# A change to a kernel

A Trainium2 kernel in Tile. Each change is traced through the code before it is run; then its result is given, and at the end why.

## The inputs

From the reference program:

~~~python
D_MODEL = 1024
BATCH = 1
SEQ = 1024
DEPTH = 1
N_ATT_HEADS = 4
ATT_DK = 64
ATT_DV = 2 * ATT_DK
ATT_QK_W = N_ATT_HEADS * 2 * ATT_DK
ATT_V_W = N_ATT_HEADS * ATT_DV
Q_BLOCK = 128
CHUNK = 128
SGU_GROUPS = 4
SGU_GROUP_DIM = 128
SGU_W = SGU_GROUPS * SGU_GROUP_DIM
IN_W = 2 * ATT_QK_W + ATT_V_W + 2 * SGU_W
BRANCH_W = ATT_V_W + SGU_W
N_EXPERTS = 16
CAP_FACTOR = 2
D_FF_EXPERT = 2048
EPS = 1e-6
kernel_name = "hybrid_diffattn_sgu_ec_moe_encoder"
_drawn_inputs = setup_inputs
def setup_inputs(seed: int = 0) -> dict:
    key = jax.random.key(seed)
    ks = jax.random.split(key, 24)
    f32 = jnp.float32
    L, D = DEPTH, D_MODEL
    nrm = lambda k, shape, scale: jax.random.normal(k, shape, f32) * scale
    return {
        "x": jax.random.normal(ks[0], (BATCH, SEQ, D), f32),
        "norm_mix_g": 1.0 + nrm(ks[1], (L, D), 0.02),
        "w_in": nrm(ks[2], (L, D, IN_W), D ** -0.5),
        "w_gate": nrm(ks[3], (L, D, 2 * D), D ** -0.5),
        "b_gate": nrm(ks[4], (L, 2 * D), 0.02),
        "lam_q1": nrm(ks[5], (L, ATT_DK), 0.1),
        "lam_k1": nrm(ks[6], (L, ATT_DK), 0.1),
        "lam_q2": nrm(ks[7], (L, ATT_DK), 0.1),
        "lam_k2": nrm(ks[8], (L, ATT_DK), 0.1),
        "subln_g": 1.0 + nrm(ks[9], (L, ATT_DV), 0.02),
        "sgu_ln_g": 1.0 + nrm(ks[10], (L, SGU_W), 0.02),
        "sgu_ln_b": nrm(ks[11], (L, SGU_W), 0.02),
        "sgu_w": nrm(ks[12], (L, SGU_GROUPS, CHUNK, CHUNK), CHUNK ** -0.5),
        "sgu_b": 1.0 + nrm(ks[13], (L, SGU_GROUPS, CHUNK), 0.02),
        "w_branch": nrm(ks[14], (L, BRANCH_W, D), (BRANCH_W // 2) ** -0.5),
        "w_out": nrm(ks[15], (L, D, D), D ** -0.5),
        "norm_ffn_g": 1.0 + nrm(ks[16], (L, D), 0.02),
        "w_router": nrm(ks[17], (L, D, N_EXPERTS), D ** -0.5),
        "w_e_gate": nrm(ks[18], (L, N_EXPERTS, D, D_FF_EXPERT), D ** -0.5),
        "w_e_up": nrm(ks[19], (L, N_EXPERTS, D, D_FF_EXPERT), D ** -0.5),
        "w_e_down": nrm(ks[20], (L, N_EXPERTS, D_FF_EXPERT, D), D_FF_EXPERT ** -0.5),
        "final_norm_g": 1.0 + nrm(ks[21], (D,), 0.02),
    }
def setup_inputs(seed=0):
    import zlib
    import numpy as np
    out = dict(_drawn_inputs(seed))
    spreads = {}
    factors = {'b_gate': 8.0,
     'lam_q1': 8.0,
     'lam_k2': 3.091,
     'subln_g': 5.011,
     'sgu_ln_g': 6.726,
     'sgu_ln_b': 7.367,
     'sgu_b': 7.644,
     'norm_ffn_g': 4.49,
     'final_norm_g': 2.749}
    for name, (base, spread) in spreads.items():
        noise = np.random.default_rng([zlib.crc32(name.encode()), seed]).standard_normal(out[name].shape)
        drawn = base * np.exp(spread * noise) if base else spread * noise
        out[name] = __import__('jax').numpy.asarray(drawn.astype(out[name].dtype))
    for name, factor in factors.items():
        out[name] = (out[name] * factor).astype(out[name].dtype)
    return out
~~~

## The kernel

This version passes the check below.

~~~python
import math
from contextlib import ExitStack
import concourse.bass as bass
import concourse.tile as tile
from concourse import mybir
from concourse._compat import with_exitstack
F32 = mybir.dt.float32
F32R = mybir.dt.float32r
BF = mybir.dt.bfloat16
I32 = mybir.dt.int32
AF = mybir.ActivationFunctionType
OP = mybir.AluOpType
AX = mybir.AxisListType
S, D = 1024, 1024
H = 4
E, CAP = 16, 128
EPS = 1e-6
LAMBDA_INIT = 0.2
NSLOT = 30
NEXTRA = 16
POOLC = 512
GSA = (2,) * 10 + (3,) * 3 + (4,) * 3
FILL = (0, 2, 2, 2) + (1, 1, 0, 1) * 7 + (1, 1, 1, 1)
PU, PS_, PG, PV, PQK, PBS, PBA, PO = 0, 4, 8, 24, 28, 36, 40, 44
NPRE = 52
def slope(h):
    return 2.0 ** (-8.0 * (h + 1) / H)
def f32(ap):
    return ap.bitcast(F32)
@with_exitstack
def block_kernel(ctx, tc, x, wpre, wexp, cols, rows, sguw, out):
    nc = tc.nc
    ctx.enter_context(tc.manual_schedule())
    cst = ctx.enter_context(tc.tile_pool(name="cst", bufs=1))
    big = ctx.enter_context(tc.tile_pool(name="big", bufs=1))
    sml = ctx.enter_context(tc.tile_pool(name="sml", bufs=2))
    ext = ExitStack()
    extra = {"pool": ext.enter_context(tc.tile_pool(name="ext0", bufs=1))}
    psp = ctx.enter_context(tc.tile_pool(name="psp", bufs=1, space=bass.MemoryType.PSUM))
    drm = ctx.enter_context(tc.tile_pool(name="drm", bufs=1, space=bass.MemoryType.DRAM))
    def slot(shape, dt, name):
        return big.tile(shape, dt, name=name, tag="s", bufs=NSLOT)
    def slot2(shape, dt, name):
        return extra["pool"].tile(shape, dt, name=name, tag="s2", bufs=NEXTRA)
    def slot3(shape, dt, name):
        return extra["mid"].tile(shape, dt, name=name, tag="s3", bufs=8)
    def pbig(name, shape=(128, 1024)):
        return psp.tile(list(shape), F32, name=name, tag="P", bufs=3)
    def psml(name, shape=(128, 512)):
        return psp.tile(list(shape), F32, name=name, tag="t", bufs=2)
    mm = nc.tensor.matmul
    raw, hi, lo = {}, {}, {}
    state = {"load": 0, "split": 0, "live2": 0}
    where = {0: False, 1: False}
    NPIECE = NPRE + E * 48
    order, place = [], {}
    for j in range(E * 4 + 1):
        if j < E * 4:
            place["gu", j] = NPRE + len(order)
            order += [j * 12 + k for k in range(8)]
        if j > 0:
            place["down", j - 1] = NPRE + len(order)
            order += [(j - 1) * 12 + 8 + k for k in range(4)]
    def load(i):
        in2 = i >= NPRE and state["live2"] < NEXTRA
        state["live2"] += in2
        where[i] = in2
        t = (slot2 if in2 else slot3 if PBS <= i < PBA else slot)([128, 1024], F32, "raw")
        src = wpre[i] if i < NPRE else wexp[order[i - NPRE]]
        nc.sync.dma_start(t, src)
        raw[i] = t
    def split(i):
        new = slot3 if PBS <= i < PBA else slot
        h = new([128, 1024], F32R, "whi")
        l = new([128, 1024], F32R, "wlo")
        r = raw.pop(i)
        nc.scalar.activation(h, r, AF.Copy)
        nc.vector.tensor_sub(l, r, f32(h))
        hi[i], lo[i] = h, l
        state["live2"] -= where.pop(i)
    def advance(i, sa, ra, end=NPIECE):
        while state["load"] <= min(i + ra, end - 1):
            load(state["load"])
            state["load"] += 1
        while state["split"] <= min(i + sa, end - 1):
            split(state["split"])
            state["split"] += 1
    def stream(i, sa, room):
        while state["split"] <= min(i + sa, NPIECE - 1):
            if state["load"] == state["split"]:
                load(state["load"])
                state["load"] += 1
            split(state["split"])
            state["split"] += 1
        while state["load"] < NPIECE and state["load"] - state["split"] + 2 * (state["split"] - i) < room:
            load(state["load"])
            state["load"] += 1
    def take(i):
        return hi.pop(i), lo.pop(i)
    colt = cst.tile([128, 33 + 128], F32, name="colt")
    nc.gpsimd.dma_start(colt, cols)
    g_mix, b_gate, g_sub, g_ffn = colt[:, 0:8], colt[:, 8:24], colt[:, 24:25], colt[:, 25:33]
    w_r = colt[:, 33:161].rearrange("p (k e) -> p k e", k=8)
    ramp = cst.tile([128, 128], F32, name="ramp")
    nc.gpsimd.iota(ramp, pattern=[[1, 128]], base=0, channel_multiplier=-1,
                   allow_small_or_imprecise_dtypes=True)
    ident = cst.tile([128, 128], F32, name="ident")
    nc.vector.tensor_scalar(ident, ramp, 0.0, None, op0=OP.is_equal)
    tri = cst.tile([128, 128], BF, name="tri")
    nc.vector.tensor_scalar(tri, ramp, 0.0, None, op0=OP.is_ge)
    ones_b = cst.tile([128, 128], BF, name="ones_b")
    nc.vector.memset(ones_b, 1.0)
    ones_f = cst.tile([128, 128], F32, name="ones_f")
    nc.vector.memset(ones_f, 1.0)
    slots_f = cst.tile([128, 128], F32, name="slots_f")
    nc.gpsimd.iota(slots_f, pattern=[[1, 128]], base=1, channel_multiplier=0,
                   allow_small_or_imprecise_dtypes=True)
    tabs = cst.tile([128, 1920], F32, name="tabs")
    nc.gpsimd.iota(tabs, pattern=[[1, 1920]], base=-896, channel_multiplier=-1,
                   allow_small_or_imprecise_dtypes=True)
    stat = cst.tile([128, 8, 8], F32, name="stat")
    acc_d = drm.tile([S, D], F32, name="acc_d")
    h2_d = drm.tile([S, D], F32, name="h2_d")
    gate_d = drm.tile([16, 128, 1024], F32, name="gate_d")
    stk_d = drm.tile([15, 128, 1024], F32R, name="stk_d")
    def bcast_row(t, lo_, n):
        nc.gpsimd.dma_start(t, bass.AP(tensor=rows.tensor, offset=rows.offset + lo_, ap=[[0, 128], [1, n]]))
    def rstd_of(dst, ssq, n, eng=None):
        nc.vector.tensor_scalar(dst, ssq, 1.0 / n, EPS, op0=OP.mult, op1=OP.add)
        nc.vector.reciprocal(dst, dst)
        nc.scalar.activation(dst, dst, AF.Sqrt)
    xt = []
    for t in range(8):
        v = slot([128, 1024], F32, "x")
        nc.sync.dma_start(v, x[t * 128:(t + 1) * 128, :])
        xt.append(v)
        if t == 3:
            load(0)
            load(1)
            state["load"] = 2
    hT = [(slot2([128, 1024], F32R, "hTh"), slot2([128, 1024], F32R, "hTl")) for _ in range(8)]
    def norm_x(n):
        for t in range(4 * n, 4 * n + 4):
            j = slot([128, 1024], F32, "junk")
            nc.scalar.activation(j, xt[t], AF.Square, accum_out=stat[:, 0, t:t + 1])
            rstd_of(stat[:, 1, t:t + 1], stat[:, 0, t:t + 1], D)
            nc.vector.tensor_scalar(xt[t], xt[t], stat[:, 1, t:t + 1], None, op0=OP.mult)
    def turn_x(n, k):
        p = psml("pT")
        for j in range(4):
            nc.tensor.transpose(p[:, j * 128:(j + 1) * 128], xt[4 * n + j][:, k * 128:(k + 1) * 128], ident)
        h_, l_ = hT[k][0][:, n * 512:(n + 1) * 512], hT[k][1][:, n * 512:(n + 1) * 512]
        nc.scalar.activation(h_, p, AF.Copy, scale=g_mix[:, k:k + 1])
        nc.vector.scalar_tensor_tensor(l_, p, g_mix[:, k:k + 1], f32(h_), op0=OP.mult, op1=OP.subtract)
    def gemm_k(p, w, n, k):
        ks, ns = slice(k * 128, (k + 1) * 128), slice(n * 512, (n + 1) * 512)
        (wh, wl), (rhh, rhl) = w, hT[k]
        mm(p[:, ns], wh[:, ks], rhh[:, ns], start=(k == 0), stop=False)
        mm(p[:, ns], wh[:, ks], rhl[:, ns], start=False, stop=False)
        mm(p[:, ns], wl[:, ks], rhh[:, ns], start=False, stop=(k == 7))
    def gemm_t(p, w):
        (wh, wl) = w
        for k in range(8):
            ks = slice(k * 128, (k + 1) * 128)
            rhh, rhl = hT[k]
            for a, b, first, last in ((wh, rhh, k == 0, False), (wh, rhl, False, False),
                                      (wl, rhh, False, k == 7)):
                for n in range(2):
                    mm(p[:, n * 512:(n + 1) * 512], a[:, ks], b[:, n * 512:(n + 1) * 512], start=first, stop=last)
    def gemm_n(p, lhs, ws):
        for k in range(8):
            lh, ll = lhs(k)
            wh, wl = ws[k // 2]
            wh, wl = wh[:, (k % 2) * 512:(k % 2 + 1) * 512], wl[:, (k % 2) * 512:(k % 2 + 1) * 512]
            mm(p, lh, wh, start=(k == 0), stop=False)
            mm(p, lh, wl, start=False, stop=False)
            mm(p, ll, wh, start=False, stop=(k == 7))
    norm_x(0)
    advance(PU, 0, 1)
    uT = []
    def u_out(p):
        u = slot([128, 1024], F32, "uT")
        nc.scalar.activation(u, p, AF.Gelu)
        uT.append(u)
    pu0, pu1 = pbig("pu"), pbig("pu")
    w0 = take(PU)
    for k in range(8):
        turn_x(0, k)
        if k == 2:
            advance(PU, 1, 1)
        if k > 0:
            gemm_k(pu0, w0, 0, k - 1)
    gemm_k(pu0, w0, 0, 7)
    w1 = take(PU + 1)
    norm_x(1)
    for k in range(8):
        gemm_k(pu1, w1, 0, k)
    for k in range(9):
        if k < 8:
            turn_x(1, k)
        if k > 0:
            gemm_k(pu0, w0, 1, k - 1)
            gemm_k(pu1, w1, 1, k - 1)
        if k == 4:
            advance(PU + 2, 0, 4)
    lng = slot([128, 2, 512], F32, "lng")
    bcast_row(lng, 0, 1024)
    sgub = slot([128, 768], F32, "sgub")
    bcast_row(sgub, 1024, 768)
    swt = slot([128, 4, 128], F32, "swt")
    nc.gpsimd.dma_start(swt, sguw)
    xt = w0 = w1 = None
    for b in range(2, 4):
        advance(PU + b, b - 1, b + 2)
        p = pbig("pu")
        gemm_t(p, take(PU + b))
        if b == 2:
            u_out(pu0)
            u_out(pu1)
        u_out(p)
    pu0 = pu1 = None
    def col_tok(t):
        return lambda k: (hT[k][0][:, t * 128:(t + 1) * 128], hT[k][1][:, t * 128:(t + 1) * 128])
    advance(PS_, 3, 5)
    ws = [take(PS_ + j) for j in range(4)]
    sn = []
    for t in range(8):
        p = psml("psn") if t % 2 else pbig("psn", (128, 512))
        v = slot([128, 512], F32, "sn")
        gemm_n(p, col_tok(t), ws)
        nc.scalar.activation(v, p, AF.Gelu, accum_out=stat[:, 2, t:t + 1])
        nc.vector.tensor_scalar(stat[:, 3, t:t + 1], stat[:, 2, t:t + 1], -1.0 / 512, None, op0=OP.mult)
        nc.vector.tensor_scalar(v, v, stat[:, 3, t:t + 1], None, op0=OP.add)
        jk = slot([128, 512], F32, "junk")
        nc.scalar.activation(jk, v, AF.Square, accum_out=stat[:, 4, t:t + 1])
        sn.append(v)
        if t >= 4:
            advance(PG, min(t - 4, 2), 4)
    ws = None
    rstd_of(stat[:, 5, :], stat[:, 4, :], 512)
    def norm_s(t):
        nc.vector.scalar_tensor_tensor(sn[t], sn[t], stat[:, 5, t:t + 1], lng[:, 0], op0=OP.mult, op1=OP.mult)
        nc.vector.tensor_add(sn[t], sn[t], lng[:, 1])
    lam = cst.tile([128, 4], F32, name="lam")
    lj = cst.tile([128, 64], F32, name="lj")
    for j in range(2):
        o = 512 + 128 * j
        nc.vector.scalar_tensor_tensor(lj, sgub[:, o:o + 64], 1.0, sgub[:, o + 64:o + 128], op0=OP.mult,
                                       op1=OP.mult, accum_out=lam[:, j:j + 1])
    def gate_block(b):
        advance(PG + b, GSA[b], GSA[b] + 3)
        p = pbig("pg")
        gemm_t(p, take(PG + b))
        g = slot([128, 1024], F32, "gst")
        nc.scalar.activation(g, p, AF.Sigmoid, bias=b_gate[:, b:b + 1])
        nc.gpsimd.dma_start(gate_d[b], g)
    bT = uT
    def spatial(g):
        p = pbig("pz")
        for c in range(8):
            mm(p[:, c * 128:(c + 1) * 128], sn[c][:, g * 128:(g + 1) * 128], swt[:, g, :], start=True, stop=True)
        z = slot([128, 8, 128], F32, "z")
        nc.vector.tensor_tensor(z, p.rearrange("p (c t) -> p c t", c=8),
                                sgub[:, None, g * 128:(g + 1) * 128].to_broadcast([128, 8, 128]), op=OP.add)
        nc.vector.tensor_mul(uT[g], uT[g], z.rearrange("p c t -> p (c t)"))
    for b in range(16):
        gate_block(b)
        if b < 2:
            for t in range(4 * b, 4 * b + 4):
                norm_s(t)
        if b == 2:
            nc.scalar.activation(tabs, tabs, AF.Abs)
            nc.scalar.activation(tabs, tabs, AF.Copy, scale=-1.0)
        if 2 <= b < 6:
            spatial(b - 2)
    sn = None
    nc.scalar.activation(lam[:, 0:2], lam[:, 0:2], AF.Exp)
    nc.vector.tensor_sub(lam[:, 2:3], lam[:, 1:2], lam[:, 0:1])
    nc.vector.tensor_scalar(lam[:, 2:3], lam[:, 2:3], -LAMBDA_INIT, None, op0=OP.add)
    advance(PV, 3, 6)
    ws = [take(PV + j) for j in range(4)]
    vv = [(slot([128, 8, 128], F32R, "vh"), slot([128, 8, 128], F32R, "vl")) for _ in range(H)]
    for tp in range(4):
        if tp:
            advance(PQK - 1, 1 if tp < 3 else 2, 4, PBS)
        p = pbig("pv")
        for j in range(2):
            gemm_n(p[:, j * 512:(j + 1) * 512], col_tok(2 * tp + j), ws)
        pr = p.rearrange("p (a h d) -> p a h d", a=2, h=H)
        for h, (vh, vl) in enumerate(vv):
            nc.scalar.activation(vh[:, 2 * tp:2 * tp + 2], pr[:, :, h], AF.Copy)
            nc.vector.tensor_sub(vl[:, 2 * tp:2 * tp + 2], pr[:, :, h], f32(vh[:, 2 * tp:2 * tp + 2]))
    ws = None
    bhl = []
    def split_b(g):
        bh, bl = slot([128, 1024], F32R, "bh"), slot([128, 1024], F32R, "bl")
        nc.scalar.activation(bh, bT[g], AF.Copy)
        nc.vector.tensor_sub(bl, bT[g], f32(bh))
        bT[g] = None
        bhl.append((bh, bl))
    stk = {}
    for pos, h in enumerate(reversed(range(H))):
        Q = [slot([128, 1024], F32R, f"Q{c}") for c in range(2)]
        K = [slot([128, 1024], F32R, f"K{c}") for c in range(2)]
        LQ = slot([128, 1024], F32R, "LQ")
        LK = slot([128, 1024], F32R, "LK")
        for j, (dst, lw, sc) in enumerate(((Q, LQ, 0.125 / slope(h)), (K, LK, 1.0))):
            advance(PQK + 2 * pos + j, 1, 3, PBS)
            p = pbig("pqk")
            gemm_t(p, take(PQK + 2 * pos + j))
            for c in range(2):
                r, o = slice(64 * c, 64 * c + 64), slice(64 - 64 * c, 128 - 64 * c)
                nc.scalar.activation(dst[c][r], p[r], AF.Copy, scale=sc)
                nc.vector.scalar_tensor_tensor(lw[r], p[r], sc, f32(dst[c][r]), op0=OP.mult, op1=OP.subtract)
                nc.gpsimd.dma_start(dst[c][o], dst[c][r] if j == 0 else lw[r])
        st = [Q[0], Q[1], K[0], K[1], LQ]
        if h >= 1:
            for j in range(5):
                nc.gpsimd.dma_start(stk_d[(h - 1) * 5 + j], st[j])
        else:
            stk[h] = st
        split_b(pos)
    hT = None
    ext.close()
    att = ExitStack()
    attp = extra["mid"] = att.enter_context(tc.tile_pool(name="attp", bufs=1))
    oT = []
    steps = [(h, qt) for h in range(H) for qt in range(8)]
    PR, AA, AT, ZZ = {}, {}, {}, {}
    ssq = cst.tile([128, 32], F32, name="ssq")
    zall = cst.tile([128, 2, 32], F32, name="zall")
    def scores(i):
        h, qt = steps[i]
        Q0, Q1, K0, K1, LQ = stk[h]
        PR[i] = []
        for c, (Qc, Kc) in enumerate(((Q0, K0), (Q1, K1))):
            p = pbig("pS")
            r = slice(64 * c, 64 * c + 64)
            qs = slice(qt * 128, qt * 128 + 128)
            for n in range(2):
                ns = slice(n * 512, n * 512 + 512)
                mm(p[:, ns], Qc[:, qs], Kc[:, ns], start=True, stop=False)
                mm(p[:, ns], LQ[r, qs], Kc[r, ns], start=False, stop=True)
            PR[i].append(p)
        if qt == 7:
            stk.pop(h)
    def biasmax(i, c):
        h, qt = steps[i]
        if c == 0:
            ZZ[i] = sml.tile([128, 8], F32, name="zz", bufs=4)
        s = slot([128, 1024], F32, "sc")
        nc.vector.tensor_tensor_reduce(s, PR[i][c], tabs[:, 896 - qt * 128:1920 - qt * 128], -slope(h), 3.0e38,
                                       op0=OP.add, op1=OP.min, accum_out=ZZ[i][:, c:c + 1])
        PR[i][c] = s
    def expo(i, c):
        s = PR[i][c]
        nc.scalar.activation(s, s, AF.Exp, bias=ZZ[i][:, c:c + 1], scale=-1.0, accum_out=zall[:, c, i:i + 1])
    def weight(i):
        zz = ZZ.pop(i)
        p0, p1 = PR.pop(i)
        nc.vector.reciprocal(zz[:, 2:3], zall[:, 1, i:i + 1])
        nc.vector.scalar_tensor_tensor(zz[:, 3:4], zz[:, 2:3], zall[:, 0, i:i + 1], lam[:, 2:3], op0=OP.mult,
                                       op1=OP.mult)
        a, b = slice(0, POOLC), slice(POOLC, 1024)
        nc.gpsimd.tensor_tensor(p1[:, a], p1[:, a], zz[:, 3:4].to_broadcast([128, POOLC]), op=OP.mult)
        nc.gpsimd.tensor_tensor(p0[:, a], p0[:, a], p1[:, a], op=OP.add)
        nc.vector.scalar_tensor_tensor(p0[:, b], p1[:, b], zz[:, 3:4], p0[:, b], op0=OP.mult, op1=OP.add)
        AA[i] = p0
    def turn(i):
        a = AA[i]
        p = pbig("pA", (128, 8, 128))
        for k in range(8):
            nc.tensor.transpose(p[:, k, :], a[:, k * 128:(k + 1) * 128], ident)
        AA[i] = p
    def a_hi(i):
        qt = steps[i][1]
        if qt % 2 == 0:
            AT[0] = attp.tile([128, 8, 256], F32R, name="aTh", bufs=2)
            AT[1] = attp.tile([128, 8, 256], F32R, name="aTl", bufs=2)
        q2 = (qt % 2) * 128
        nc.scalar.activation(AT[0][:, :, q2:q2 + 128], AA[i], AF.Copy)
    def a_lo(i):
        h, qt = steps[i]
        q2 = (qt % 2) * 128
        nc.vector.tensor_sub(AT[1][:, :, q2:q2 + 128], AA.pop(i), f32(AT[0][:, :, q2:q2 + 128]))
        if qt % 2 == 1:
            for part in range(2):
                todo.append((h, qt // 2, AT[0], AT[1], part))
    todo = []
    OA = {}
    def av():
        if not todo:
            return
        h, g, th, tl, part = todo.pop(0)
        if part == 0 and g % 2 == 0:
            if g == 0:
                oT.append(slot([128, 1024], F32, "oT"))
            OA[0] = psml("pO")
        p = OA[0][:, (g % 2) * 256:(g % 2 + 1) * 256]
        vh, vl = vv[h]
        for k in range(4 * part, 4 * part + 4):
            mm(p, vh[:, k, :], th[:, k, :], start=(k == 0), stop=False)
            mm(p, vl[:, k, :], th[:, k, :], start=False, stop=False)
            mm(p, vh[:, k, :], tl[:, k, :], start=False, stop=(k == 7))
        if part == 1:
            nc.scalar.activation(oT[h][:, g * 256:g * 256 + 256], p, AF.Copy)
            if g == 3:
                vv[h] = None
    def gate_in(b):
        g = (slot3 if mids[0] else slot)([128, 1024], F32, "gin")
        nc.sync.dma_start(g, gate_d[b])
        return g
    late = []
    mids = [True]
    def finish(m, ns, p, dt):
        nc.vector.tensor_mul(m[:, ns], m[:, ns], p)
        if ns.stop == 1024:
            nc.sync.dma_start(gate_d[8 + dt], m)
    def branch_b():
        for dt in range(8):
            if dt % 2 == 0:
                w = take(PBS + dt // 2)
            m = gate_in(8 + dt)
            for n in range(2):
                ns = slice(n * 512, n * 512 + 512)
                p = psml("pys")
                for k in range(4):
                    o = (dt % 2) * 512 + k * 128
                    for c, (x_, y_) in enumerate(((0, 0), (0, 1), (1, 0))):
                        mm(p, w[x_][:, o:o + 128], bhl[k][y_][:, ns], start=(k == 0 and c == 0),
                           stop=(k == 3 and c == 2))
                    if k == 1:
                        yield
                late.append((finish, m, ns, p, dt))
                if dt % 2 and n == 0:
                    late.append((advance, PBS + dt // 2 + 1, 0, 1))
                yield
    g_sub8 = cst.tile([128, 1], F32, name="g_sub8")
    nc.vector.tensor_scalar(g_sub8, g_sub, 1.0 - LAMBDA_INIT, None, op0=OP.mult)
    zinv = cst.tile([128, 32], F32, name="zinv")
    ahl = []
    def squares(h):
        sq = slot([128, 1024], F32, "sq")
        nc.scalar.activation(sq, oT[h], AF.Square)
        return sq
    def sumsq(hs, sqs):
        p = pbig("pq", (128, 32))
        for h, sq in zip(hs, sqs):
            for j in range(8):
                mm(p[:, h * 8 + j:h * 8 + j + 1], sq[:, j * 128:(j + 1) * 128], ones_f[:, 0:1], start=True,
                   stop=True)
        c = slice(8 * hs[0], 8 * hs[-1] + 8)
        nc.vector.reciprocal(zinv[:, c], zall[:, 0, c])
        nc.vector.tensor_tensor(ssq[:, c], p[:, c], zinv[:, c], op=OP.mult)
        nc.vector.tensor_mul(ssq[:, c], ssq[:, c], zinv[:, c])
        rstd_of(ssq[:, c], ssq[:, c], 128)
        nc.vector.tensor_mul(ssq[:, c], ssq[:, c], zinv[:, c])
    def subln(h):
        ah, al = slot([128, 1024], F32R, "ah"), slot([128, 1024], F32R, "al")
        sq = slot([128, 1024], F32, "sq")
        p = pbig("pss")
        for j in range(8):
            c = h * 8 + j
            nc.tensor.transpose(p[:, j * 128:(j + 1) * 128], ssq[:, c:c + 1].to_broadcast([128, 128]), ident)
        nc.vector.scalar_tensor_tensor(sq, oT[h], g_sub8, p, op0=OP.mult, op1=OP.mult)
        nc.scalar.activation(ah, sq, AF.Copy)
        nc.vector.tensor_sub(al, sq, f32(ah))
        oT[h] = None
        ahl.append((ah, al))
    n = len(steps)
    advance(PBS - 1, 0, 2)
    fill = branch_b()
    SQ = {}
    for i in range(-1, n + 3):
        if i + 1 < n:
            h, qt = steps[i + 1]
            if h < 3 and qt < 5:
                stk.setdefault(h + 1, []).append(slot([128, 1024], F32R, f"ST{qt}"))
                nc.gpsimd.dma_start(stk[h + 1][qt], stk_d[h * 5 + qt])
            scores(i + 1)
        if 0 < i <= n:
            turn(i - 1)
            a_hi(i - 1)
        av()
        for _ in range(FILL[i + 1]):
            next(fill, None)
        if i + 1 < n:
            biasmax(i + 1, 0)
            expo(i + 1, 0)
        if 0 <= i < n:
            weight(i)
        if i + 1 < n:
            biasmax(i + 1, 1)
            expo(i + 1, 1)
        if 0 < i <= n:
            a_lo(i - 1)
        if i == -1:
            late.append((advance, PBS, 0, 1))
        while late:
            f, *args = late.pop(0)
            f(*args)
        if 28 <= i < 31:
            SQ[i - 28] = squares(i - 28)
        if i == 31:
            sumsq(range(3), [SQ.pop(h) for h in range(3)])
        if 32 <= i < 35:
            subln(i - 32)
    vv = None
    sq = squares(3)
    for _ in range(4):
        next(fill, None)
    sumsq((3,), (sq,))
    for _ in fill:
        pass
    while late:
        f, *args = late.pop(0)
        f(*args)
    bT = uT = bhl = None
    mids[0] = False
    att.close()
    moe = ExitStack()
    extra["pool"] = moe.enter_context(tc.tile_pool(name="ext1", bufs=1))
    mT = [(slot2([128, 8, 128], F32R, "mh"), slot2([128, 8, 128], F32R, "ml")) for _ in range(8)]
    state["live2"] = 16
    def branch_a(p, w, dt, ks):
        for k in ks:
            o = (dt % 2) * 512 + k * 128
            for c, (x_, y_) in enumerate(((0, 0), (0, 1), (1, 0))):
                for n in range(2):
                    ns = slice(n * 512, n * 512 + 512)
                    mm(p[:, ns], w[x_][:, o:o + 128], ahl[k][y_][:, ns], start=(k == 0 and c == 0),
                       stop=(k == 3 and c == 2))
    P = {}
    for dt in range(8):
        if dt % 2 == 0:
            advance(PBA + dt // 2, 1, 3)
            w = take(PBA + dt // 2)
        ga, gb = gate_in(dt), gate_in(8 + dt)
        if dt == 0:
            P[0], P[1] = pbig("pya"), pbig("pya")
            branch_a(P[0], w, 0, range(3))
            branch_a(P[1], w, 1, range(3))
            subln(3)
        if dt > 1:
            P[dt] = pbig("pya")
            branch_a(P[dt], w, dt, range(4))
        else:
            branch_a(P[dt], w, dt, (3,))
        nc.vector.tensor_mul(ga, ga, P.pop(dt))
        nc.vector.tensor_add(ga, ga, gb)
        for t, (mh, ml) in enumerate(mT):
            nc.scalar.activation(mh[:, dt, :], ga[:, t * 128:(t + 1) * 128], AF.Copy)
            nc.vector.tensor_sub(ml[:, dt, :], ga[:, t * 128:(t + 1) * 128], f32(mh[:, dt, :]))
    ahl = oT = None
    gfb = slot([128, 1024], F32, "gfb")
    bcast_row(gfb, 1792, 1024)
    wr = cst.tile([128, 8, 16], F32, name="wr")
    nc.vector.tensor_tensor(wr, w_r, g_ffn[:, :, None].to_broadcast([128, 8, 16]), op=OP.mult)
    advance(PO, 7, 7)
    wo = [take(PO + k) for k in range(8)]
    def prefetch(n):
        for _ in range(n):
            load(state["load"])
            state["load"] += 1
    aff = cst.tile([128, 8, 16], F32, name="aff")
    theta = cst.tile([16, 1], F32, name="theta")
    def sort_steps(t):
        pt = psml("paT", (16, 128))
        nc.tensor.transpose(pt, aff[:, t, :], ident)
        cur = sml.tile([16, 128], F32, name="row", bufs=2)
        nc.vector.tensor_scalar(cur, pt, 1.0 if t == 0 else -1.0, None, op0=OP.mult)
        dst = sml.tile([16, 128], F32, name="srt", bufs=4)
        for r in range(16):
            yield
            nc.vector.max(dst[:, 8 * r:8 * r + 8], cur)
            if r < 15:
                yield
                nx = sml.tile([16, 128], F32, name="srw", bufs=4)
                nc.vector.match_replace(nx, dst[:, 8 * r:8 * r + 8], cur, -3.0e38)
                cur = nx
        SRT[t] = dst
    def merge_steps(t):
        m = sml.tile([16, 128], F32, name="bit", bufs=4)
        yield
        nc.vector.scalar_tensor_tensor(m, SRT.pop(t), -1.0, SRT.pop("top"), op0=OP.mult, op1=OP.max)
        d = 64 if t < 7 else 0
        while d:
            nx = sml.tile([16, 128], F32, name="bit", bufs=4)
            a = m.rearrange("p (b two d) -> p b two d", two=2, d=d)
            b = nx.rearrange("p (b two d) -> p b two d", two=2, d=d)
            yield
            nc.vector.tensor_tensor(b[:, :, 0], a[:, :, 0], a[:, :, 1], op=OP.max)
            yield
            nc.vector.tensor_tensor(b[:, :, 1], a[:, :, 0], a[:, :, 1], op=OP.min)
            m = nx
            d //= 2
        SRT["top"] = m
    SRT = {}
    def weave(*gens):
        gens = list(gens)
        while gens:
            for g in list(gens):
                if next(g, gens) is gens:
                    gens.remove(g)
    def some(g, n):
        for _ in range(n):
            next(g, None)
    X2, RS = {}, {}
    def out_mm(t, hooks):
        xr = slot([128, 1024], F32, "xr")
        nc.sync.dma_start(xr, x[t * 128:(t + 1) * 128, :])
        p = pbig("po")
        mh, ml = mT[t]
        for k in range(8):
            if k in hooks:
                hooks[k]()
            wh, wl = wo[k]
            for a, b, f, l in ((mh, wh, k == 0, False), (mh, wl, False, False), (ml, wh, False, k == 7)):
                for n in range(2):
                    mm(p[:, n * 512:(n + 1) * 512], a[:, k, :], b[:, n * 512:(n + 1) * 512], start=f, stop=l)
        state["live2"] -= 2
        prefetch(2)
        X2[t] = xr, p
    def add_x(t):
        xr, p = X2[t]
        nc.vector.tensor_add(xr, xr, p)
        nc.gpsimd.dma_start(acc_d[t * 128:t * 128 + 128, :], xr)
        X2[t] = xr
    RT = {}
    def route_a(t):
        xr = X2[t]
        xT = slot([128, 8, 128], F32, "xT")
        pt = pbig("pxT", (128, 8, 128))
        for k in range(8):
            nc.tensor.transpose(pt[:, k, :], xr[:, k * 128:(k + 1) * 128], ident)
        h2 = slot([128, 1024], F32, "h2")
        rs = sml.tile([128, 8], F32, name="rs", bufs=3)
        nc.scalar.activation(h2, xr, AF.Square, accum_out=rs[:, 0:1])
        nc.scalar.activation(xT, pt, AF.Copy)
        rstd_of(rs[:, 1:2], rs[:, 0:1], D)
        nc.gpsimd.tensor_tensor(h2, xr, rs[:, 1:2].to_broadcast([128, 1024]), op=OP.mult)
        nc.gpsimd.tensor_tensor(h2, h2, gfb, op=OP.mult)
        nc.gpsimd.dma_start(h2_d[t * 128:t * 128 + 128, :], h2)
        RT[t] = xT, rs
    def route_b(t):
        xT, rs = RT.pop(t)
        pl = psml("pl", (128, 16))
        for k in range(8):
            mm(pl, xT[:, k, :], wr[:, k, :], start=(k == 0), stop=(k == 7))
        nc.vector.tensor_reduce(rs[:, 2:3], pl, axis=AX.X, op=OP.max)
        nc.vector.scalar_tensor_tensor(rs[:, 3:4], rs[:, 2:3], -1.0, rs[:, 1:2], op0=OP.mult, op1=OP.mult)
        nc.scalar.activation(aff[:, t, :], pl, AF.Exp, bias=rs[:, 3:4], scale=rs[:, 1:2], accum_out=rs[:, 4:5])
        nc.vector.reciprocal(rs[:, 5:6], rs[:, 4:5])
        nc.vector.tensor_scalar(aff[:, t, :], aff[:, t, :], rs[:, 5:6], None, op0=OP.mult)
    sorts = {}
    def start_sort(t):
        sorts[t] = sort_steps(t)
        some(sorts[t], 1)
        if t == 1:
            SRT["top"] = SRT.pop(0)
    for t in range(8):
        hooks = {}
        if t >= 2:
            hooks[1] = lambda: start_sort(t - 2)
        if t >= 1:
            hooks[4] = lambda: route_a(t - 1)
        out_mm(t, hooks)
        if t >= 2:
            weave(*([sorts.pop(t - 2)] + ([merge_steps(t - 3)] if t >= 4 else [])))
        if t >= 1:
            route_b(t - 1)
        add_x(t)
    start_sort(6)
    route_a(7)
    s6, m5 = sorts.pop(6), merge_steps(5)
    for _ in range(8):
        some(s6, 1)
        some(m5, 1)
    route_b(7)
    some(s6, 2)
    some(m5, 2)
    start_sort(7)
    weave(s6, m5, sorts.pop(7))
    weave(merge_steps(6))
    weave(merge_steps(7))
    nc.vector.tensor_reduce(theta, SRT["top"], axis=AX.X, op=OP.min)
    mT = wo = None
    prefetch(18)
    pth = psml("pth", (128, 16))
    nc.tensor.transpose(pth, theta.to_broadcast([16, 128]), ident[:16, :16])
    thb = cst.tile([128, 16], F32, name="thb")
    nc.vector.tensor_copy(thb, pth)
    thbb = thb[:, None, :].to_broadcast([128, 8, 16])
    gt = cst.tile([128, 8, 16], BF, name="gt")
    eq = cst.tile([128, 8, 16], BF, name="eq")
    nc.vector.tensor_tensor(eq, aff, thbb, op=OP.is_equal)
    nc.vector.tensor_tensor(gt, aff, thbb, op=OP.is_gt)
    def prefix(p, m, last):
        mm(p, tri, m, start=True, stop=False)
        for t in range(1, 8):
            mm(p[:, t:, :], ones_b, m[:, t - 1:t, :].to_broadcast([128, 8 - t, 16]), start=False,
               stop=last and t == 7)
    pc = psml("pc", (128, 8, 16))
    prefix(pc, eq, False)
    for t in range(8):
        mm(pc, ones_b, gt[:, t:t + 1, :].to_broadcast([128, 8, 16]), start=False, stop=(t == 7))
    sel = cst.tile([128, 8, 16], BF, name="sel")
    nc.vector.scalar_tensor_tensor(sel, pc, float(CAP), eq, op0=OP.is_le, op1=OP.mult)
    nc.vector.tensor_add(sel, sel, gt)
    pc2 = psml("pc2", (128, 8, 16))
    prefix(pc2, sel, True)
    slotm = cst.tile([128, 8, 16], F32, name="slotm")
    nc.vector.tensor_tensor(slotm, pc2, sel, op=OP.mult)
    aux = cst.tile([128, 8, 16, 5], BF, name="aux")
    tmp = cst.tile([128, 8, 16], F32, name="auxt")
    nc.gpsimd.iota(aux[:, :, :, 0], pattern=[[1, 8], [0, 16]], base=0, channel_multiplier=0,
                   allow_small_or_imprecise_dtypes=True)
    nc.gpsimd.iota(aux[:, :, :, 1], pattern=[[0, 8], [0, 16]], base=0, channel_multiplier=1,
                   allow_small_or_imprecise_dtypes=True)
    nc.vector.tensor_copy(aux[:, :, :, 2], aff)
    nc.vector.tensor_tensor(tmp, aff, aux[:, :, :, 2], op=OP.subtract)
    nc.vector.tensor_copy(aux[:, :, :, 3], tmp)
    nc.vector.tensor_tensor(aux[:, :, :, 4], tmp, aux[:, :, :, 3], op=OP.subtract)
    IDX, GV, XS, XT, HT, GU = {}, {}, {}, {}, {}, {}
    def prep(e):
        oh = slot([128, 8, 128], BF, "oh")
        nc.vector.tensor_tensor(oh, slots_f[:, None, :].to_broadcast([128, 8, 128]),
                                slotm[:, :, e:e + 1].to_broadcast([128, 8, 128]), op=OP.is_equal)
        pa = psml("pa", (128, 8))
        for t in range(8):
            mm(pa[:, 0:5], oh[:, t, :], aux[:, t, e, :], start=(t == 0), stop=(t == 7))
        ax = sml.tile([128, 8], F32, name="ax", bufs=3)
        nc.vector.tensor_copy(ax[:, 0:5], pa[:, 0:5])
        idx = sml.tile([128, 1], I32, name="idx", bufs=3)
        nc.vector.scalar_tensor_tensor(idx, ax[:, 0:1], 128.0, ax[:, 1:2], op0=OP.mult, op1=OP.add)
        nc.vector.tensor_add(ax[:, 5:6], ax[:, 2:3], ax[:, 3:4])
        nc.vector.tensor_add(ax[:, 6:7], ax[:, 5:6], ax[:, 4:5])
        xs = slot([128, 1024], F32, "xs")
        nc.gpsimd.indirect_dma_start(out=xs, out_offset=None, in_=h2_d[:, :],
                                     in_offset=bass.IndirectOffsetOnAxis(ap=idx[:, :1], axis=0))
        IDX[e], GV[e], XS[e] = idx, ax[:, 6:7], xs
    def xst(e):
        xh, xl = slot([128, 8, 128], F32R, "xh"), slot([128, 8, 128], F32R, "xl")
        for j in range(2):
            pt = psml("pxs", (128, 4, 128))
            for k in range(4):
                nc.tensor.transpose(pt[:, k, :], XS[e][:, (4 * j + k) * 128:(4 * j + k + 1) * 128], ident)
            js = slice(4 * j, 4 * j + 4)
            nc.scalar.activation(xh[:, js], pt, AF.Copy)
            nc.vector.tensor_sub(xl[:, js], pt, f32(xh[:, js]))
        XS.pop(e)
        XT[e] = (xh, xl)
    MSA, ROOM = 4, 33
    def gu(e, q, mid):
        xh, xl = XT[e]
        p = pbig("pgu")
        base = place["gu", e * 4 + q]
        for k in range(8):
            if k == 4:
                mid()
            stream(base + k, MSA, ROOM)
            wh, wl = take(base + k)
            for a, b, f, l in ((xh, wh, k == 0, False), (xh, wl, False, False), (xl, wh, False, k == 7)):
                for n in range(2):
                    mm(p[:, n * 512:(n + 1) * 512], a[:, k, :], b[:, n * 512:(n + 1) * 512], start=f, stop=l)
        hh = slot([128, 2, 512], F32, "hh")
        nc.scalar.activation(hh[:, 0], p[:, 0:512], AF.Silu)
        nc.vector.tensor_mul(hh[:, 1], hh[:, 0], p[:, 512:1024])
        HT[e, q] = hh
    Y = {}
    def turn_h(e, q):
        hh = HT[e, q]
        pt = psml("pht", (128, 4, 128))
        for f in range(4):
            nc.tensor.transpose(pt[:, f, :], hh[:, 1, f * 128:(f + 1) * 128], ident)
        ht = slot([128, 2, 4, 128], F32R, "ht")
        nc.scalar.activation(ht[:, 0], pt, AF.Copy)
        nc.vector.tensor_sub(ht[:, 1], pt, f32(ht[:, 0]))
        HT[e, q] = ht
    def down(e, q):
        ht = HT.pop((e, q))
        if q == 0:
            Y[e] = pbig("py")
        p = Y[e]
        base = place["down", e * 4 + q]
        for f in range(4):
            stream(base + f, MSA, ROOM)
            wh, wl = take(base + f)
            st, en = q == 0 and f == 0, q == 3 and f == 3
            for a, b, s_, l in ((0, wh, st, False), (0, wl, False, False), (1, wh, False, en)):
                for n in range(2):
                    mm(p[:, n * 512:(n + 1) * 512], ht[:, a, f, :], b[:, n * 512:(n + 1) * 512],
                       start=s_, stop=l)
        if q == 3 and e == E - 1:
            y = slot([128, 1024], F32, "y")
            j = slot([128, 1024], F32, "fj")
            nc.vector.scalar_tensor_tensor(y, p, GV[e], LAST[0], op0=OP.mult, op1=OP.add)
            rs = sml.tile([128, 8], F32, name="rs", bufs=3)
            nc.scalar.activation(j, y, AF.Square, accum_out=rs[:, 0:1])
            rstd_of(rs[:, 1:2], rs[:, 0:1], D)
            nc.vector.scalar_tensor_tensor(j, y, rs[:, 1:2], LAST[1], op0=OP.mult, op1=OP.mult)
            nc.gpsimd.indirect_dma_start(out=out[:, :], out_offset=bass.IndirectOffsetOnAxis(
                ap=IDX[e][:, :1], axis=0), in_=j, in_offset=None)
        elif q == 3:
            y = slot([128, 1024], F32, "y")
            nc.scalar.activation(y, p, AF.Copy, scale=GV[e])
            nc.gpsimd.indirect_dma_start(out=acc_d[:, :], out_offset=bass.IndirectOffsetOnAxis(
                ap=IDX[e][:, :1], axis=0), in_=y, in_offset=None, compute_op=OP.add)
            Y.pop(e)
    LAST = []
    def finals_in():
        gn = slot([128, 1024], F32, "gn")
        bcast_row(gn, 2816, 1024)
        own = slot([128, 1024], F32, "own")
        nc.gpsimd.indirect_dma_start(out=own, out_offset=None, in_=acc_d[:, :],
                                     in_offset=bass.IndirectOffsetOnAxis(ap=IDX[E - 1][:, :1], axis=0))
        LAST.extend((own, gn))
        for t in range(8):
            v = slot([128, 1024], F32, "fx")
            nc.sync.dma_start(v, acc_d[t * 128:(t + 1) * 128, :])
            LAST.append(v)
    def finals_out():
        rs = cst.tile([128, 2, 8], F32, name="rsf")
        fx, gn = LAST[2:], LAST[1]
        for t in range(8):
            j = slot([128, 1024], F32, "fj")
            nc.scalar.activation(j, fx[t], AF.Square, accum_out=rs[:, 0, t:t + 1])
        rstd_of(rs[:, 1], rs[:, 0], D)
        for t in range(8):
            nc.vector.scalar_tensor_tensor(fx[t], fx[t], rs[:, 1, t:t + 1], gn, op0=OP.mult, op1=OP.mult)
            nc.sync.dma_start(out[t * 128:(t + 1) * 128, :], fx[t])
    prep(0)
    stream(NPRE, 3, 37)
    xst(0)
    prev = None
    for e in range(E):
        for q in range(4):
            def mid():
                if prev:
                    turn_h(*prev)
                if q == 2 and e + 1 < E:
                    xst(e + 1)
                if q == 0 and e + 1 < E:
                    prep(e + 1)
            gu(e, q, mid)
            if (e, q) == (E - 1, 3):
                finals_in()
            if prev:
                down(*prev)
            prev = (e, q)
    turn_h(*prev)
    stream(NPIECE - 4, 4, ROOM)
    finals_out()
    down(*prev)
    moe.close()
def _pack(inputs):
    import numpy as np
    a = {k: np.asarray(v) for k, v in inputs.items()}
    w_in, w_gate, w_br, w_out = a["w_in"][0], a["w_gate"][0], a["w_branch"][0], a["w_out"][0]
    def cols(w):
        return [b.reshape(8, 128, 128).transpose(1, 0, 2).reshape(128, 1024)
                for b in np.split(w, w.shape[1] // 128, axis=1)]
    def wide(w):
        return [w[256 * j:256 * j + 256].reshape(2, 128, 512).transpose(1, 0, 2).reshape(128, 1024)
                for j in range(4)]
    def branch(w):
        v = w.reshape(4, 128, 4, 2, 128).transpose(2, 1, 3, 0, 4)
        return [v[j].reshape(128, 1024) for j in range(4)]
    q, k, v, u, s = (w_in[:, 512 * j:512 * j + 512] for j in range(5))
    qk = [m for pair in list(zip(cols(q), cols(k)))[::-1] for m in pair]
    pre = cols(u) + wide(s) + cols(w_gate) + wide(v) + qk + branch(w_br[512:]) + branch(w_br[:512]) \
        + [w_out[128 * j:128 * j + 128] for j in range(8)]
    wpre = np.stack(pre)
    ex = np.empty((E, 4, 12, 128, 1024), w_out.dtype)
    gate, up, down = a["w_e_gate"][0], a["w_e_up"][0], a["w_e_down"][0]
    ex[:, :, :8, :, :512] = gate.reshape(E, 8, 128, 4, 512).transpose(0, 3, 1, 2, 4)
    ex[:, :, :8, :, 512:] = up.reshape(E, 8, 128, 4, 512).transpose(0, 3, 1, 2, 4)
    ex[:, :, 8:] = down.reshape(E, 4, 4, 128, 1024)
    colv = np.concatenate([a["norm_mix_g"][0].reshape(8, 128).T, a["b_gate"][0].reshape(16, 128).T,
                           a["subln_g"][0].reshape(1, 128).T, a["norm_ffn_g"][0].reshape(8, 128).T,
                           a["w_router"][0].reshape(8, 128, 16).transpose(1, 0, 2).reshape(128, 128)], axis=1)
    rowv = np.concatenate([a["sgu_ln_g"][0], a["sgu_ln_b"][0], a["sgu_b"][0].reshape(-1),
                           a["lam_q1"][0], a["lam_k1"][0], a["lam_q2"][0], a["lam_k2"][0],
                           a["norm_ffn_g"][0], a["final_norm_g"]])
    sguw = a["sgu_w"][0].transpose(2, 0, 1)
    return [("x", a["x"][0]), ("wpre", wpre), ("wexp", ex.reshape(E * 48, 128, 1024)), ("cols", colv),
            ("rows", rowv), ("sguw", sguw)]
def kernel(**inputs):
    import numpy as _np
    import concourse.bacc as _bacc
    from concourse.bass_utils import run_bass_kernel_spmd as _run
    nc = _bacc.Bacc("TRN2", target_bir_lowering=False, num_devices=1)
    arrays, args = {}, []
    for name, a in _pack(inputs):
        a = _np.ascontiguousarray(a)
        arrays[name] = a
        args.append(nc.dram_tensor(name, a.shape, mybir.dt.from_np(a.dtype), kind="ExternalInput").ap())
    args.append(nc.dram_tensor("out_0", (S, D), F32, kind="ExternalOutput").ap())
    with tile.TileContext(nc) as tc:
        block_kernel(tc, *args)
    r = _run(nc, [arrays], core_ids=[0])
    return r.results[0]["out_0"].reshape(1, S, D)
~~~

## The check

Each version is built for the chip and then run in the instruction-level simulator with its race detector on. The run must end, and the outputs must be finite and agree with the reference within bounds. A version can fail by a data race, a semaphore race, a deadlock, NaN or inf, wrong values, a read of memory that it has not written, or a refusal by the build. The simulator fills memory that was never written with NaN and refuses most reads of bytes that still belong to an earlier tile. Tile gives a tile its slot at its first write; tiles of one tag take their slots in the order in which the code first writes them, while other ready work may be reordered; a deadlock over slots is found when the kernel is built.

## Change 1, to the kernel above

~~~diff
--- before.py
+++ after.py
@@ -20,7 +20,7 @@
 NEXTRA = 16
 POOLC = 512
 GSA = (2,) * 10 + (3,) * 3 + (4,) * 3
-FILL = (0, 2, 2, 2) + (1, 1, 0, 1) * 7 + (1, 1, 1, 1)
+FILL = (6, 2, 1, 1) + (1, 0, 1, 0) * 7 + (1, 1, 1, 1)
 PU, PS_, PG, PV, PQK, PBS, PBA, PO = 0, 4, 8, 24, 28, 36, 40, 44
 NPRE = 52
 def slope(h):
@@ -65,12 +65,12 @@
         in2 = i >= NPRE and state["live2"] < NEXTRA
         state["live2"] += in2
         where[i] = in2
-        t = (slot2 if in2 else slot3 if PBS <= i < PBA else slot)([128, 1024], F32, "raw")
+        t = (slot2 if in2 else slot3 if PBS < i < PBA else slot)([128, 1024], F32, "raw")
         src = wpre[i] if i < NPRE else wexp[order[i - NPRE]]
         nc.sync.dma_start(t, src)
         raw[i] = t
     def split(i):
-        new = slot3 if PBS <= i < PBA else slot
+        new = slot3 if PBS < i < PBA else slot
         h = new([128, 1024], F32R, "whi")
         l = new([128, 1024], F32R, "wlo")
         r = raw.pop(i)
@@ -305,7 +305,7 @@
         LQ = slot([128, 1024], F32R, "LQ")
         LK = slot([128, 1024], F32R, "LK")
         for j, (dst, lw, sc) in enumerate(((Q, LQ, 0.125 / slope(h)), (K, LK, 1.0))):
-            advance(PQK + 2 * pos + j, 1, 3, PBS)
+            advance(PQK + 2 * pos + j, 1, 3, PBS + 1)
             p = pbig("pqk")
             gemm_t(p, take(PQK + 2 * pos + j))
             for c in range(2):
@@ -319,7 +319,8 @@
                 nc.gpsimd.dma_start(stk_d[(h - 1) * 5 + j], st[j])
         else:
             stk[h] = st
-        split_b(pos)
+        for g in ((0,), (1,), (2, 3), ())[pos]:
+            split_b(g)
     hT = None
     ext.close()
     att = ExitStack()
@@ -412,6 +413,10 @@
         return g
     late = []
     mids = [True]
+    def flush():
+        while late:
+            f, *args = late.pop(0)
+            f(*args)
     def finish(m, ns, p, dt):
         nc.vector.tensor_mul(m[:, ns], m[:, ns], p)
         if ns.stop == 1024:
@@ -468,10 +473,14 @@
         oT[h] = None
         ahl.append((ah, al))
     n = len(steps)
-    advance(PBS - 1, 0, 2)
+    advance(PBS, 0, 1)
     fill = branch_b()
     SQ = {}
     for i in range(-1, n + 3):
+        if i == -1:
+            for _ in range(FILL[0]):
+                next(fill, None)
+                flush()
         if i + 1 < n:
             h, qt = steps[i + 1]
             if h < 3 and qt < 5:
@@ -482,7 +491,7 @@
             turn(i - 1)
             a_hi(i - 1)
         av()
-        for _ in range(FILL[i + 1]):
+        for _ in range(FILL[i + 1] if i >= 0 else 0):
             next(fill, None)
         if i + 1 < n:
             biasmax(i + 1, 0)
@@ -494,11 +503,7 @@
             expo(i + 1, 1)
         if 0 < i <= n:
             a_lo(i - 1)
-        if i == -1:
-            late.append((advance, PBS, 0, 1))
-        while late:
-            f, *args = late.pop(0)
-            f(*args)
+        flush()
         if 28 <= i < 31:
             SQ[i - 28] = squares(i - 28)
         if i == 31:
@@ -512,9 +517,7 @@
     sumsq((3,), (sq,))
     for _ in fill:
         pass
-    while late:
-        f, *args = late.pop(0)
-        f(*args)
+    flush()
     bT = uT = bhl = None
     mids[0] = False
     att.close()
~~~

### Trace

1. The diff, hunk by hunk.
- `FILL`: first entry 0 becomes 6; the later entries are redistributed.
- `load`, `split`: piece 36 (`PBS`) moves from tag "s3" (8 slots, pool `attp`) to tag "s" (30 slots).
- QK loop: the `end` of `advance` goes from 36 to 37, so piece 36 is loaded and split there.
- `split_b`: groups 2 and 3 are both split at pos 2, none at pos 3. Tag "s".
- `flush()`: the drain of `late` under a name.
- `advance(PBS, 0, 1)` replaces `advance(PBS - 1, 0, 2)`; six `next(fill)` with flushes run before `scores(0)`; the `late.append((advance, PBS, 0, 1))` at i == -1 goes. Touches PSUM tag "t" (2 slots), "s3", `gate_d`.

2. Does piece 36 exist when taken? The loop calls `advance(28 + 2*pos + j, 1, 3, 37)`. At i=33 (pos 2, j 1) loads run to min(36,36), so raw 36 is loaded. At i=35 (pos 3, j 1) splits run to 36. `PBS < 36` is false, so `slot` is used and `extra["mid"]`, not yet defined, is not touched. Then `advance(36, 0, 1)` loads 37 into "s3", after `attp` opens. `take(36)` at dt 0 finds both halves.

3. `FILL` indexing. It has 4+28+4 = 36 entries; i+1 runs 0..35. The sum is 10+14+4 = 28 in both versions (old: 6+21+4 = 31; so the sums differ, new 28). Each dt has 4 yields, 32 in all. After the loop, four `next(fill, None)` bring the count to 32 and `for _ in fill` ends the generator.

4. The tail, nexts 29 to 32, is dt 7 without a flush between. `take(39)` occurs at next 25, after the `advance(39, 0, 1)` queued at next 22 (dt 5, n 0) is flushed at the end of that iteration. Next 30 queues `finish` for n 0 and `advance(40, 0, 1)`; next 32 queues n 1. Two "pys" tiles take the two "t" slots. Is one still held by "pO"? The last `a_lo` is i=32 (step 31), its two parts run at i=33 and 34, and the copy into `oT[3]` ends that tile. Next 28 at i=34 is flushed there. `sumsq` uses `pbig`. Both slots are free, and `flush()` releases them. `gin` for dt 7 needs one "s3" slot: 39 hi/lo and raw 40 (loaded by `advance(39,0,1)`; 40 is `PBA`, so it lies in "s") leave room.

5. "t" slots in the loop: one open "pO" and one "pys" at most? A "pys" spans two nexts. FILL[1]=2 (i=0) gives nexts 7, 8; i=1 gives 9; i=2 gives 10; then i=3 gives 11, i=4 none, i=5 gives 12. One "pys" is open at a time, finished by `flush()` before the next opens. A new "pO" is opened by `av()` only after the previous one had part 1 of its odd g copied. Two slots suffice.

6. The early nexts. Next 1–4 are dt 0, next 5–6 are dt 1 n 0; next 6 queues `advance(37, 0, 1)`, which splits 37 and loads 38. `bhl[0..3]` are all filled by pos 2. `gate_d[8]`, `gate_d[9]` were written by `gate_block`. "s3" holds raw37, two `gin`, hi/lo 37, raw38: 6 of 8. `m` of dt 1 stays open to next 8, a plain tile with tracked accesses.

7. Tag "s" pressure in the QK loop, the real change. The question is whether more than 30 tiles are live at a first write whose release needs later code. Standing tiles: `vv` 8. `lng`, `sgub`, `swt`, `sn`, `ws` have had their last reads. `hT` is in "s2".
Entry to pos 0: `advance(27, 2, 4, 36)` left splits to 29, loads to 31.
Pos 2 start: `vv` 8, `bhl` 4, `bT[2]`, `bT[3]` 2 = 14. j 0 (i=32): hi/lo 32, 33 = 4, raw 34, 35 = 2; total 20; Q0, Q1, LQ make 23 at most. j 1 (i=33): 32 released; load 36, split 34: hi/lo 33, 34 = 4, raw 34, 35, 36 = 3; 14+3+7 = 24; K0, K1, LK make 26. Then `split_b(2)`, `split_b(3)`: the stack tiles leave by DMA to `stk_d`, already issued; peak below 30.
Pos 3 start: `vv` 8 + `bhl` 8 = 16; hi/lo 34, raw 35, 36: 20. j 0: split 35 gives 22, then 21; Q0, Q1, LQ give 24, with 34 released 22. j 1: split 36 gives 24, then 23 (16 + 3 + hi/lo 35, 36); K0, K1, LK: 26 at most, then 35 and LK release: 16+5+2 = 23.

8. Tag "s" in attention. Base at i=-1: `vv` 8, `bhl` 8, `stk[0]` 5 = 21, plus hi/lo 36 until next 8 (i=0).
- i=-1: ST0, two "sc": 23+1+2 = 26.
- i=0: ST1 (27); nexts 7, 8 are written before `biasmax`, so 36 releases: 25; `biasmax(1,0)` 26; `weight(0)` frees p1: 25; `biasmax(1,1)` 26.
- From i=1 the "s" population is that of the old version: no piece 36, and raw 40 arrives at next 22. New cumulative counts: after i=2, 10; next 11+k at i=3+2k, so next 22 at i=25. Old: 6 after i=2, three per four trips, next 22 near i=23–24. Raw 40 arrives later, which lowers pressure.
- The end: `bhl` now lives past the loop, to next 32. Old: 27 after i=30, 31 after i=34, so `bhl` also outlived the loop. `advance(40,0,1)` came at old next 30 (i=33); now after the loop. At `squares(3)`: `bhl` 8, `ahl` 6, `oT[3]`, raw 40, `sq` = 17.

9. Slot hand-out with in-order queues. A raw load of 36 on the sync queue at i=33 needs a free slot at about 24 live, and every release counted in step 7 comes from earlier code. The removed block held only a queued `advance`, whose split of 36 now sits in step 2; no wait goes with it, since Tile derives them. `split(37)` at next 6 lands on ScalarE and VectorE before `biasmax(0,0)` and depends only on the load of raw 37.

10. Space and legality. No pool changes size and no new instruction form appears. `attp` tiles are now first written before `scores(0)`, after `ext.close()`; raw 37 is written at the same code position as the old raw 36, behind the last readers of `hT` through the pool release.

11. Weighing. No certain fault was found. The riskiest new access is the pair hi/lo 36 held in tag "s" across pos 3 and into i=0, peaking at 27 of 30, closed by `take(PBS + dt // 2)` finishing at next 8 ahead of `biasmax`. A slot deadlock remains the residual risk. The forecast is a pass.

Verdict before the run: it passes the check (chance of passing: 82 in 100).

### Result

The version passed the check.

## Why change 1 passed

A near version deadlocked:

~~~text
DeadlockException: Deadlock detected!
Tile pys_2647 (needed by I-2648, InstMatmult from kernel.py::431) is waiting for a slot of tag 't' of pool 'psp' (bufs=2); all of that tag's slots are held by pys_2619, pys_2632.
If the tiles on a line above must be live at the same time, raise bufs= for their tag or give some of them another tag.
  line 901, in kernel: with tile.TileContext(nc) as tc:
~~~

From that version to this one:

~~~diff
--- before.py
+++ after.py
@@ -414,4 +414,8 @@
     late = []
     mids = [True]
+    def flush():
+        while late:
+            f, *args = late.pop(0)
+            f(*args)
     def finish(m, ns, p, dt):
         nc.vector.tensor_mul(m[:, ns], m[:, ns], p)
@@ -477,4 +481,5 @@
             for _ in range(FILL[0]):
                 next(fill, None)
+                flush()
         if i + 1 < n:
             h, qt = steps[i + 1]
@@ -499,7 +504,5 @@
         if 0 < i <= n:
             a_lo(i - 1)
-        while late:
-            f, *args = late.pop(0)
-            f(*args)
+        flush()
         if 28 <= i < 31:
             SQ[i - 28] = squares(i - 28)
@@ -515,7 +518,5 @@
     for _ in fill:
         pass
-    while late:
-        f, *args = late.pop(0)
-        f(*args)
+    flush()
     bT = uT = bhl = None
     mids[0] = False
~~~

The place that separates this version from the near one is PSUM tag "t" (`bufs=2`) during the six `next(fill, None)` calls at `i == -1`. Each "pys" tile spans two nexts, so these calls open three tiles, at nexts 1, 3 and 5. A tile's last reader is the `tensor_mul` in `finish`, which `branch_b` only queues in `late`. The added `flush()` after each next issues that `finish` at nexts 2, 4 and 6, ahead of the next tile's first matmul.

The near version lacks that `flush()`. Its message says pys_2647, needed by the matmul I-2648, waits for tag 't' while pys_2619 and pys_2632 hold both slots. The cycle is likely this:
- The third tile's matmul stands ahead of `scores(0)` on TensorE.
- The undrained `finish` calls stand behind `biasmax(0, 0)` on VectorE.
- `biasmax(0, 0)` reads the output of `scores(0)`.

The rule comes from the message and the code: a tag such as "t" cannot have more live tiles than `bufs`, and where a tile's last access is a read, as for "pys" here, its slot frees only after that last reader. Tile found that deadlock while building, so no program existed.

The kernel before the change had `FILL[0]` = 0 and at most two nexts between drains inside the loop. The tail (nexts 29 to 32) has no flush but opens only two tiles. Behaviour on the chip: not run.

The trace in hindsight. Step 5's rule, a "pys" "finished by `flush()` before the next opens", decided it, but its count starts at next 7. Step 6 walked nexts 1 to 6 and counted only "s3", never the three "pys" tiles against two slots. Step 11 therefore ranked tag "s" as riskiest and did not name the early `flush()`.

Step 3's "28 in both versions" is false: the old sum is 6+21+4 = 31, as its own parenthesis says. The tag "s" counts of steps 7 and 8 (26, 23, 27, 17) recount correctly. Step 10's order "through the pool release" rested on unprinted builder behaviour. The pass settles the residual slot-deadlock doubt for this build.

To carry over. When a change runs more steps of a generator in a row and the reads that release its tiles are deferred to a queue, count the tiles of each tag opened between two drains against `bufs`, beginning with the newly added steps.
